# A change to a kernel

A Trainium2 kernel in raw Bass. Each change is traced through the code before it is run; then its result is given, and at the end why.

## The inputs

From the reference program:

~~~python
D_MODEL = 1024
BATCH = 1
SEQ = 512
DEPTH = 2
GRID_W = 64
CTX_LEN = 256
HEAD_DIM = 64
ROPE_THETA = 10000.0
Q_BLOCK = 128
RMS_EPS = 1e-6
H_A = 8
NOPE_A = 64
ROPE_A = 32
V_A = 64
Q_LORA = 384
KV_LORA = 256
H_B = 8
KV_B = 2
G_B = H_B // KV_B
AB_IN = Q_LORA + KV_LORA + ROPE_A + H_B * HEAD_DIM + 2 * KV_B * HEAD_DIM
AB_OUT = H_A * V_A + H_B * HEAD_DIM
H_C = 16
WIN_R = 8
WIN_C = 16
C_WIDTH = H_C * HEAD_DIM
N_GROUPS = 4
EXPERTS_PER_GROUP = 8
N_EXPERTS = N_GROUPS * EXPERTS_PER_GROUP
TOP_K = 2
D_EXPERT = 512
MOE_BLOCK = 128
N_EVEN = (DEPTH + 1) // 2
N_ODD = DEPTH // 2
RET_HEADS = 4
RET_HEAD_DIM = 128
RET_CHUNK = 128
DSA_HEADS = 8
DSA_HEAD_DIM = 64
DSA_PATTERNS = ((128, 1), (512, 4), (2048, 16))
DSA_BLOCK = 128
T5_BUCKETS = 32
T5_MAX_DIST = 2048
MLSTM_HEADS = 4
MLSTM_HEAD_DIM = 256
MLSTM_CHUNK = 128
MLSTM_CONV = 4
D_FF = 2816
FFN_CONV = 3
LN_EPS = 1e-5
DEEPNORM_ALPHA = (2.0 * DEPTH) ** 0.25
DEEPNORM_BETA = (8.0 * DEPTH) ** -0.25
N_ODD_2 = DEPTH // 2
def setup_inputs(seed=0):
    out = dict(first_inputs(seed))
    for name, value in second_inputs(seed + 1).items():
        if name != "x":
            out[name + "_2"] = value
    return out
def setup_inputs(seed=0):
    import zlib
    import numpy as np
    out = dict(_drawn_inputs(seed))
    spreads = {}
    factors = {'norm_mix': 2.919,
     'mla_q_norm': 5.634,
     'mla_kv_norm': 3.095,
     'gqa_q_norm': 6.619,
     'gqa_k_norm': 6.248,
     'na_rpb': 8.0,
     'moe_b_rg': 8.0,
     'moe_b_re': 4.073,
     'rel_bias_2': 6.45,
     'odd_conv_w_2': 5.348,
     'ffn_conv_b_2': 8.0}
    for name, (base, spread) in spreads.items():
        noise = np.random.default_rng([zlib.crc32(name.encode()), seed]).standard_normal(out[name].shape)
        drawn = base * np.exp(spread * noise) if base else spread * noise
        out[name] = __import__('jax').numpy.asarray(drawn.astype(out[name].dtype))
    for name, factor in factors.items():
        out[name] = (out[name] * factor).astype(out[name].dtype)
    return out
~~~

## The kernel

This version passes the check below. Parts that the changes do not touch are left out, as marked.

~~~python
import math
from contextlib import ExitStack
import numpy as np
import concourse.bass as bass
from concourse import mybir
F32 = mybir.dt.float32
F32R = mybir.dt.float32r
I32 = mybir.dt.int32
ACT = mybir.ActivationFunctionType
ALU = mybir.AluOpType
AX = mybir.AxisListType
PART = 128
BANK = 512
D = 1024
DC = D // PART
CTX, SEQ = 256, 512
TOK = CTX + SEQ
CTX_T, SEQ_T, TOK_T = CTX // PART, SEQ // PART, TOK // PART
# ... lines 19 to 21 left out
ROWS = SEQ // GRID_W
H_A, NOPE_A, ROPE_A, V_A, Q_LORA, KV_LORA = 8, 64, 32, 64, 384, 256
QK_A = NOPE_A + ROPE_A
H_B, KV_B, HEAD = 8, 2, 64
# ... lines 26 to 28 left out
QUERY_COLS = WIN_C
# ... lines 30 to 32 left out
N_GROUPS, PER_GROUP, N_EXPERTS, D_EXPERT = 4, 8, 32, 512
EC = D_EXPERT // PART
SLOTS, SMALL = 64, 32
RET_H, RET_D = 4, 128
# ... lines 37 to 41 left out
FC = D_FF // PART
# ... lines 43 to 46 left out
QUADS, PAIR = PART // QUAD, 2 * QUAD
NORM_GK = H_B // 2
NORM_CQ, NORM_CKV = NORM_GK + 1, NORM_GK + 2
# ... lines 50 to 59 left out
    at = {}
    for b, entries in enumerate(PARAM_BLOCKS):
        r = 0
        for name, rows in entries:
# ... lines 64 to 144 left out
class NormJob:
    def __init__(self, n, src, dst, gain, bias, size, by_column=False):
        self.n, self.src, self.dst, self.gain, self.bias, self.inv_n, self.by_column = n, src, dst, gain, bias, 1.0 / size, by_column
class Load:
    def __init__(self, slot, source, ring, after):
        self.slot, self.source, self.ring, self.after = slot, source, ring, after
class Ready:
    def __init__(self, ahead):
        self.ahead, self.ring, self.after = ahead, None, None
class Product:
    def __init__(self, operands, shape, take, load, engine, finish):
        self.operands, self.shape, self.take, self.load, self.engine, self.finish = operands, shape, take, load, engine, finish
class Ahead:
    def __init__(self, P, pieces, into=None):
        if into is None:
            P.ahead_loads += len(pieces)
        self.pieces, self.into = pieces, P.ahead_in if into is None else into
        self.arrived = 16 * (P.ahead_loads if into is None else len(pieces))
# ... lines 163 to 167 left out
class FirstSlab:
    PARTS = 2
    def __init__(self, nc, P, first, tiles, sem):
        self.nc, self.P, self.first = nc, P, first
        self.hi, self.lo = tiles
        self.rounded, self.split = sem("first_rounded"), sem("first_split")
        self.made = False
# ... lines 175 to 188 left out
class Link:
    def __init__(self, eng, sem):
        self.eng, self.sem, self.n = eng, sem, 0
# ... lines 192 to 195 left out
def scope(nc, ctx, tag):
    sems = []
    def release():
        for s in sems:
            nc.gpsimd.sem_clear(s)
            nc.release_semaphore(s)
    ctx.callback(release)
    def sb(name, shape, dt=F32):
        return ctx.enter_context(nc.sbuf_tensor(f"{tag}_{name}", shape, dt))
    def ps(name, shape):
        return ctx.enter_context(nc.psum_tensor(f"{tag}_{name}", shape, F32))
    def sem(name):
        sems.append(nc.alloc_semaphore(f"{tag}_{name}"))
        return sems[-1]
    return sb, ps, sem
def load_stage(nc, A, K, P, ada):
    with ExitStack() as ctx:
        sb, ps, sem = scope(nc, ctx, "load")
        tokens = sb("tokens", [PART, TOK_T, D])
        rows = sb("rows", [PART, len(PARAM_BLOCKS), PART])
        turned = [ps(f"turned{n}", [PART, 4, PART]) for n in range(4)]
# ... lines 217 to 225 left out
            for name, tile in (("ident", P.ident), ("ones", P.ones), ("pick", P.pick)):
# ... lines 227 to 306 left out
class Conditioning:
    GROUP = 4 * BANK
    GROUPS = DEPTH * 6 * D // (4 * BANK)
    def __init__(self, nc, A, P):
        self.nc, self.A, self.P = nc, A, P
        self.used, self.copied, self.turned, self.biased, self.scaled = (
            nc.alloc_semaphore("ada_" + n) for n in ("used", "copied", "turned", "biased", "scaled"))
        self.slot, self.into, self.arrival, self.reuses = {}, {}, {}, {}
    def place(self, tag, slots, units):
        into = [self.nc.alloc_semaphore(f"ada_{tag}{n}") for n in range(len(slots))]
# ... lines 317 to 321 left out
        self.banks = ExitStack()
        self.rows = sb("rows", [PART, BANK])
# ... lines 324 to 334 left out
    def multiply(self, pe, u):
        g, c = divmod(u, DC)
        pe.wait_ge(self.into[u], self.arrival[u])
        if c == 0 and g >= 2:
            pe.wait_ge(self.copied, g - 1)
        for q in range(4):
            self.nc.tensor.matmul(self.acc[g % 2][q * QUAD:(q + 1) * QUAD, :], self.P.cond[:, c, :],
                                  self.slot[u][:, q * BANK:(q + 1) * BANK], start=c == 0, stop=c == DC - 1).then_inc(self.used, 1)
    def copy(self, act, g):
        act.wait_ge(self.used, 4 * DC * (g + 1))
        if g >= 1:
            act.wait_ge(self.turned, g)
        self.nc.scalar.activation(self.rows[:], self.acc[g % 2][:], ACT.Copy).then_inc(self.copied, 1)
# ... lines 348 to 354 left out
    def bias(self, dve, g):
        l, part = divmod(g, 3)
        P, V, n = self.P, self.nc.vector, self.GROUP // PART
        at = P.col["b_ada"] + g * n
# ... lines 359 to 363 left out
        if part != 1:
            which, name, sc = ((0, "norm_mix", 1), None, (1, "norm_ffn", 4))[part]
# ... lines 366 to 369 left out
class Beside:
    def __init__(self, ada, fetched, units, done):
        self.ada, self.fetched, self.units, self.done = ada, fetched, units, done
# ... lines 373 to 386 left out
class FirstGroup:
    def __init__(self, nc, P, ada, sem):
        self.nc, self.P, self.ada, self.gained = nc, P, ada, sem
# ... lines 390 to 395 left out
    def vector(self, dve):
        P = self.P
        at = P.col["gqa_q_norm"]
        self.nc.vector.tensor_scalar(P.gq_gain[:], P.cols[:, at:at + 1], HEAD ** -0.5, None, ALU.mult).then_inc(self.gained, 1)
        self.ada.bias(dve, 0)
        dve.wait_ge(self.ada.scaled, 1)
class QuadRows:
    def __init__(self, nc, n):
        self.nc, self.m = nc, n // QUADS
# ... lines 405 to 408 left out
    def spread(self, out, pick, rows, into):
        for h in range(2):
            group = slice(h * PAIR, (h + 1) * PAIR)
            for i in range(2):
                last = self.nc.tensor.matmul(out[:, h, i * self.m:(i + 1) * self.m], pick[group, i, :], rows[group, :], start=True, stop=True)
# ... lines 414 to 420 stand in the diff
        quads = [QuadRows(nc, j.n) for j in jobs]
        at = np.cumsum([0] + [j.n // QUADS for j in jobs]).tolist()
        cols = [slice(a, b) for a, b in zip(at, at[1:])]
        squares = [squares_in[:, :, 0:j.n] if squares_in is not None and n == len(jobs) - 1 else sb(f"squares{n}", [PART, C, j.n])
                   for n, j in enumerate(jobs)]
        root = sb("root", [PART, n_tok // QUADS])
        total = ps("total", [PART, BANK])
        spread = ps("spread", [PART, 2, BANK])
        by_half = [spread[:, :, 2 * a:2 * b] for a, b in zip(at, at[1:])]
# ... lines 430 to 434 left out
        summed, rooted, inverted, root_spread = sem("summed"), sem("rooted"), sem("inverted"), sem("root_spread")
        scaled, shifted = sem("scaled"), sem("shifted")
# ... lines 437 to 454 left out
        def _(act):
            for n, j in enumerate(jobs):
                for c, src in enumerate(j.src):
                    if on_dve[c]:
                        continue
                    if center:
                        act.wait_ge(centered, n * C + c + 1)
                    nc.scalar.activation(squares[n][:, c, :], j.dst[c] if center else src, ACT.Square).then_inc(by_act, 1)
            act.wait_ge(summed, 1)
# ... lines 464 to 469 stand in the diff
                        act.wait_ge(scaled, n * C + c + 1)
                        src = dst
                        if j.by_column:
                            src = squares[n][:, c, :].rearrange("p (a j m) -> p a j m", a=ROWS, m=QUERY_COLS)
                            dst = dst.rearrange("p (j a m) -> p a j m", a=ROWS, m=QUERY_COLS)
                        nc.scalar.activation(dst, src, ACT.Identity, bias=j.bias[c]).then_inc(shifted, 1)
# ... lines 476 to 479 left out
        def _(pe):
            if center:
# ... lines 482 to 486 left out
                for n in steps:
                    quads[n].spread(mean_by_half[n], P.pick, mean_rows[:, cols[n]], mean_out)
            for n, j in enumerate(jobs):
                for c in range(C):
                    if on_dve[c]:
                        pe.wait_ge(by_dve, n * n_dve + on_dve[:c].count(True) + 1)
# ... lines 493 to 502 stand in the diff
                for n in steps:
                    beside.tensor(pe, n)
        @block.vector
        def _(dve):
            V = nc.vector
            if center:
                dve.wait_ge(mean_ready, 1)
                V.tensor_scalar(mean_rows[:], mean[:, 0:n_tok // QUADS], -inv_n, None, ALU.mult).then_inc(mean_taken, 1)
                dve.wait_ge(mean_out, 2 * len(jobs))
                for n, j in enumerate(jobs):
                    for c, src in enumerate(j.src):
                        V.tensor_tensor(halves(j.dst[c]), halves(src), mean_by_half[n], ALU.add).then_inc(centered, 1)
            for n, j in enumerate(jobs):
# ... lines 516 to 521 stand in the diff
                dve.wait_ge(by_act, n_act * len(jobs))
# ... lines 523 to 528 stand in the diff
                                           ALU.mult, ALU.mult).then_inc(scaled, 1)
            if beside is not None:
                for n in steps:
                    beside.vector(dve, n)
class LatNorm:
    def __init__(self, nc, P, gain, bias, eps, center):
        self.nc, self.P, self.gain, self.bias, self.eps, self.center = nc, P, gain, bias, eps, center
        self.quads, self.m = QuadRows(nc, SEQ), SEQ // QUADS
        self.x = [P.x[:, c, LAT] for c in range(DC)]
        self.squares = [P.h[:, c, 0:SEQ] for c in range(DC)]
        self.root, self.mean_rows = (P.h[:, n, SEQ:SEQ + self.m] for n in range(2))
        self.on_dve = [not center and c % 3 == 1 for c in range(DC)]
    def place(self, sem, single, pair):
        self.total, self.spread = single[:, 0:self.m], pair[:, :, 0:2 * self.m]
        self.table_loaded, self.mean_ready, self.mean_taken, self.mean_out, self.centered = (
            sem("norm_" + n) for n in ("table_loaded", "mean_ready", "mean_taken", "mean_out", "centered"))
        self.by_act, self.by_dve, self.summed, self.rooted, self.inverted, self.root_spread = (
            sem("norm_" + n) for n in ("by_act", "by_dve", "summed", "rooted", "inverted", "root_spread"))
        self.scaled, self.shifted = sem("norm_scaled"), sem("norm_shifted")
# ... lines 548 to 565 left out
    def scalar(self, act):
        eps = self.P.eps[:, self.eps:self.eps + 1]
# ... lines 568 to 576 left out
        self.nc.scalar.activation(self.root, self.total, ACT.Sqrt, scale=1.0 / D, bias=eps).then_inc(self.rooted, 1)
    def vector(self, dve):
        V = self.nc.vector
# ... lines 580 to 592 left out
    def scale(self, dve, c):
        x = halves(self.x[c])
        self.nc.vector.scalar_tensor_tensor(x, x, self.gain(c), self.spread, ALU.mult, ALU.mult).then_inc(self.scaled, 1)
# ... lines 596 to 604 left out
    def shift(self, act, c, split):
        if self.bias is not None:
            act.wait_ge(split, c + 1)
            self.nc.scalar.activation(self.x[c], self.x[c], ACT.Identity, bias=self.bias(c)).then_inc(self.shifted, 1)
NORM_LAG = 2
def latent_norm_stage(nc, P, K, tag, parts, eps, ahead, beside):
    n_tok, RING = TOK, 3
    m = n_tok // QUADS
    with ExitStack() as ctx:
        sb, ps, sem = scope(nc, ctx, tag)
# ... lines 615 to 619 left out
        spread = [ps(f"spread{n}", [PART, 2, BANK]) for n in range(2)]
        consts_in, pick_in, by_act, by_dve, added = sem("consts_in"), sem("pick_in"), sem("by_act"), sem("by_dve"), sem("added")
        rooted, inverted, spread_ready, scaled = sem("rooted"), sem("inverted"), sem("spread_ready"), sem("scaled")
# ... lines 623 to 669 left out
def modulate_jobs(P, l, which, spans, by_column=False):
    return [NormJob(
        n=t.stop - t.start,
        src=[P.x[:, c, t] for c in range(DC)],
        dst=[P.h[:, c, t] for c in range(DC)],
        gain=[P.scale[:, l, which, c, w:w + 1] for c in range(DC)],
        bias=[P.mod[:, l, 3 * which * DC + c, w:w + 1] for c in range(DC)],
        size=D,
        by_column=by_column and t == LAT,
    ) for t, w in spans]
# ... lines 680 to 684 left out
class SplitProduct:
    def __init__(self, slab, operands, shape, take, engine=None, finish=None):
        self.slab, self.operands, self.shape, self.take, self.engine, self.finish = slab, operands, shape, take, engine, finish
def split_stage(nc, P, tag, x, slabs, products, first, engines=("act", "dve"), banks=8, beside=None, slab=None, later=None, norm=None, lead=1, then=None):
    n_x = x.shape[-1]
    with ExitStack() as ctx:
        sb, ps, sem = scope(nc, ctx, tag)
# ... lines 692 to 694 left out
        bank = [ps(f"bank{b}", [PART, BANK]) for b in range(banks)]
# ... lines 696 to 698 left out
        ready, step, finished = sem("ready"), sem("step"), sem("finished")
        taken = {e: sem(f"taken_{e}") for e in engines}
# ... lines 701 to 742 left out
        def _(pe):
# ... lines 744 to 777 left out
            for n, p in enumerate(products):
# ... lines 779 to 785 left out
                parts = parts_of(p)
# ... lines 787 to 879 left out
def half_slabs(P, w, first=0):
# ... lines 881 to 887 left out
def feature_slab(nc, products, slab, dst, spans, scale=None, func=None):
# ... lines 889 to 899 left out
def product_stage(nc, P, tag, loads, products, engines=("act", "dve"), banks=8, ahead=None, beside=None):
    with ExitStack() as ctx:
        sb, ps, sem = scope(nc, ctx, tag)
        bank = [ps(f"bank{b}", [PART, BANK]) for b in range(banks)]
        rings = sorted({ld.ring for ld in loads if ld.ring is not None})
        loaded = {r: sem(f"loaded{r}") for r in rings}
        ready = sem("ready")
        taken = {e: sem(f"taken_{e}") for e in engines}
# ... lines 908 to 973 left out
def copy_to(nc, dst, scale=None):
# ... lines 975 to 995 left out
def product(operands, shape, take, load=0, engine=None, finish=None):
# ... lines 997 to 1002 left out
    def __init__(self, P, K, kinds, sb, into):
        self.swap = {"swap_" + n: sb("swap_" + n, list(K["swap_" + n].shape)) for n in kinds}
        self.table = {"rope_" + n: sb("rope_" + n, [PART, 2, SEQ]) for n in kinds}
        Ahead.__init__(self, P, [(t[:], K[n]) for n, t in (self.swap | self.table).items()], into)
def rope_stage(nc, P, tag, tables, items, spread, beside, distances):
    with ExitStack() as ctx:
        sb, ps, sem = scope(nc, ctx, tag)
        swap, table = tables.swap, tables.table
        turned = [ps(f"turned{n}", [PART, BANK]) for n in range(2)]
        by_cos = [sb(f"by_cos{n}", [PART, BANK]) for n in range(2)]
        by_sin = [sb(f"by_sin{n}", [PART, BANK]) for n in range(2)]
        swapped, parts, rotated, copied = sem("swapped"), sem("parts"), sem("rotated"), sem("copied")
# ... lines 1015 to 1054 left out
    def __init__(self, q, k, v, keys, at, first, out, bias=None, wide=0, tables=None):
        self.q, self.k, self.v, self.keys, self.at, self.first, self.out = q, k, v, keys, at, first, out
        self.bias, self.wide, self.tables = bias, wide, tables
        self.chunks = keys // PART
def grouped(tiles, make, out):
    return [make(t, t == 0, out if t == tiles - 1 else None) for t in range(tiles)]
def attention_stage(nc, P, tag, turns, ahead=None, tables=None, store=None, also=None, windows=None, rows=None):
    PIECE = 4
    N = len(turns)
    most = max(t.keys for t in turns)
    banks = -(-most // BANK)
    biased = turns[0].bias is not None
    LEAD = 2 if biased and banks == 1 else 1
    RING = LEAD + banks
    pieces = [-(-2 * t.chunks // PIECE) for t in turns]
    before = [sum(pieces[:k]) for k in range(N + 1)]
    group = [sum(t.first for t in turns[:k + 1]) - 1 for k in range(N)]
# ... lines 1072 to 1075 left out
    with ExitStack() as ctx:
        sb, ps, sem = scope(nc, ctx, tag)
# ... lines 1078 to 1083 left out
        turned = [ps(f"turned{n}", [PART, PIECE, PART]) for n in range(RING)]
# ... lines 1085 to 1158 left out
        def _(act):
            def exponent(k, s):
# ... lines 1161 to 1164 left out
                src = (raised if biased else scores)[k % LEAD][s]
# ... lines 1166 to 1249 left out
def latent_mixer(nc, A, K, P, first, ahead, ada):
    with ExitStack() as ctx:
        sb, _, _ = scope(nc, ctx, "l0")
# ... lines 1253 to 1256 left out
        QC, KVC = Q_LORA // PART, KV_LORA // PART
# ... lines 1258 to 1260 left out
        spans = wide(TOK)
        with ExitStack() as wide_in:
# ... lines 1263 to 1279 left out
            early, late = units[0:2], units[2:]
# ... lines 1281 to 1289 left out
        with ExitStack() as low:
# ... lines 1291 to 1301 left out
            parts = [(NORM_CQ, cq[:, c, :], col("mla_q_norm")(c)) for c in range(QC)]
# ... lines 1303 to 1307 left out
            tables = RopeTables(P, K, ("a", "b"), lambda *a: up.enter_context(nc.sbuf_tensor("rope_" + a[0], a[1], F32)), sem("tables_in"))
# ... lines 1309 to 1333 left out
            spread = [(kr[NOPE_A:QK_A, :], ka[NOPE_A:QK_A, h, :]) for h in range(H_A)]
# ... lines 1335 to 1337 left out
        P.o = P.h
# ... lines 1339 to 1351 left out
        sb, _, sem = scope(nc, ctx, "l0w")
# ... lines 1353 to 1362 left out
def out_stage(nc, P, tag, slabs, o, spans, take, first, then=None):
    products = []
    for j in range(DC):
        slab, at = divmod(j * PART, HALF_SLAB)
# ... lines 1367 to 1369 left out
    split_stage(nc, P, tag, o, slabs, products, first, engines=("dve",), then=then)
FIXED = 2
PIECES, WIDE_PIECES = 6, 4
PIECE = 4 * D_EXPERT
class Visit:
    def __init__(self, rank, number, small):
        self.rank, self.number, self.small = rank, number, small
class ExpertPlan:
    RING = 18
    OWN = 13
    def __init__(self, n_tok):
        last = N_EXPERTS - FIXED
# ... lines 1382 to 1392 left out
        ranks = list(range(last, N_EXPERTS))
# ... lines 1394 to 1423 left out
        self.at = {piece: n for n, piece in enumerate(self.order)}
        self.slot, self.nth, self.after = [], [], []
# ... lines 1426 to 1435 left out
class ExpertWeights:
    def __init__(self, nc, A, P, l, plan, sb, sem):
        self.nc, self.A, self.l, self.plan = nc, A, l, plan
        self.raw = [sb(f"raw{n}", [PART, PIECE])[:] for n in range(plan.OWN - 1)]
        self.raw += [P.h[:].rearrange("p c n -> p (c n)")[:, n * PIECE:(n + 1) * PIECE] for n in range(3)]
        self.raw += [P.ahead[:].rearrange("p c n -> p (c n)")[:, n * PIECE:(n + 1) * PIECE] for n in range(2)]
        self.late = sb("late", [PART, PIECE])[:]
        self.raw.append(self.late)
        self.raw_in = [sem(f"raw_in{n}") for n in range(plan.RING)]
# ... lines 1445 to 1459 left out
class RouteInputs:
    LOGITS = N_GROUPS + N_EXPERTS
    def __init__(self, A, K, l, plan, weights, sb, sem):
        self.A, self.K, self.l, self.plan, self.weights = A, K, l, plan, weights
        self.w_route = sb("w_route", [PART, DC, self.LOGITS])
        self.b_route = sb("b_route", [PART, self.LOGITS])
        self.earlier, self.count, self.slot = (sb(n, [PART, PART]) for n in ("earlier", "count", "slot"))
        self.token, self.tie, self.number = sb("token", [PART, TOK_T]), sb("tie", [PART, N_EXPERTS]), sb("number", [PART, 1])
        self.half_row, self.quarter_row = sb("half_row", [PART, plan.main]), sb("quarter_row", [PART, plan.main])
        self.w_in, self.consts_in = sem("w_in"), sem("consts_in")
        self.n_consts = 16 * 10
    def start(self, sp):
        sp.dma_start(self.w_route[:, :, 0:N_GROUPS], rows_of(self.A["moe_w_rg"][self.l])).then_inc(self.w_in, 16)
        sp.dma_start(self.w_route[:, :, N_GROUPS:], rows_of(self.A["moe_w_re"][self.l])).then_inc(self.w_in, 16)
        sp.dma_start(self.b_route[:, 0:N_GROUPS], self.A["moe_b_rg"][self.l:self.l + 1, :].to_broadcast([PART, N_GROUPS])).then_inc(self.consts_in, 16)
        sp.dma_start(self.b_route[:, N_GROUPS:], self.A["moe_b_re"][self.l:self.l + 1, :].to_broadcast([PART, N_EXPERTS])).then_inc(self.consts_in, 16)
        for name, t in (("earlier", self.earlier), ("count", self.count), ("slot", self.slot), ("token", self.token),
                        ("tie", self.tie), ("number", self.number)):
            sp.dma_start(t[:], self.K[name]).then_inc(self.consts_in, 16)
        for name, t in (("half_row", self.half_row), ("quarter_row", self.quarter_row)):
# ... lines 1480 to 1485 stand in the diff
    plan = ExpertPlan(n_tok)
    EXTRA, BLOCKS, MAIN, N = plan.extra, plan.blocks, plan.main, plan.count
    AHEAD, LAST = FIXED * PIECES, N_EXPERTS - FIXED
    PAIRS = -(-N // 2)
# ... lines 1490 to 1496 stand in the diff
        slot_token = sb("slot_token", [PART, BLOCKS], I32)
        row_of = sb("row_of", [PART, NT, 2], I32)
        weight = sb("weight", [PART, NT, 2])
# ... lines 1500 to 1507 left out
        def gather(rows, tokens, into):
            nc.gpsimd.indirect_dma_start(rows, None, P.h_dram[0:n_tok, :], bass.IndirectOffsetOnAxis(ap=tokens, axis=0),
                                         bounds_check=n_tok - 1, oob_is_err=False).then_inc(into, 16)
# ... lines 1511 to 1516 left out
        def half(s):
            return slice(s % 2 * SLOTS, s % 2 * SLOTS + slots(s))
        def slots(s):
            return SMALL if plan.visits[s].small else SLOTS
        def gathers_until(m):
# ... lines 1522 to 1528 stand in the diff
            HIDDEN, COLUMNS = DC * PART, EC * SLOTS
            feats0, hidden0 = sb("feats0", [PART, DC * PART]), sb("hidden0", [PART, D_EXPERT])
            second = sb("second", [PART, HIDDEN + D_EXPERT])
            outputs = sb("outputs", [PART, 2 * (COLUMNS + BANK)])
            feats = [t.rearrange("p (c n) -> p c n", c=DC) for t in (feats0[:], second[:, 0:HIDDEN])]
            hidden = [hidden0[:], second[:, HIDDEN:]]
            columns = [outputs[:, n * COLUMNS:(n + 1) * COLUMNS].rearrange("p (c n) -> p c n", c=EC) for n in range(2)]
            result = [outputs[:, 2 * COLUMNS + n * BANK:2 * COLUMNS + (n + 1) * BANK] for n in range(2)]
            feats_ps = ps("feats_ps", [PART, DC, PART])
# ... lines 1538 to 1545 stand in the diff
            def turn_rows(n):
                by_chunk = rows_in[n][:].rearrange("t (c p) -> t c p", c=DC)
                for c in range(DC):
                    last = nc.tensor.transpose(feats_ps[:, c, :], by_chunk[:, c, :], P.ident[:])
# ... lines 1550 to 1601 left out
            RING, HALF = 3, DC // 2
# ... lines 1603 to 1613 left out
            def passing(name):
                passed_by.append(nc.alloc_semaphore(f"{tag}r_{name}"))
                return passed_by[-1]
            def release_passed():
                for p in passed_by:
# ... lines 1619 to 1626 stand in the diff
                size = math.prod(shape)
                flat = tile[:, at:at + size]
                if len(shape) == 1:
                    return flat, at + size
# ... lines 1631 to 1642 stand in the diff
            extra_of, at = carve(outputs, at, N_EXPERTS)
            passed, at = carve(outputs, at, 2 * NT, plan.most - 1)
            match, at = carve(outputs, at, N_EXPERTS)
            match = match[0:N_EXPERTS, :]
            token_in_block, _ = carve(outputs, 0, 2, NT, BLOCKS)
            chosen, at = carve(second, 0, 2, NT, N_EXPERTS)
# ... lines 1649 to 1651 left out
            slot_hot, _ = carve(second, 0, 2, NT, PART)
            ended, _ = carve(second, 0, EXTRA, N_EXPERTS)
            larger, _ = carve(feats0, 0, N_EXPERTS, N_EXPERTS)
            filled, at = carve(hidden0, 0, N_EXPERTS, plan.most)
            key, at = carve(hidden0, at, N_EXPERTS)
            place_of, at = carve(hidden0, at, N_EXPERTS)
# ... lines 1658 to 1665 stand in the diff
            extras_known = sem("extras_known")
            top = sb("top", [PART, 3, NT])
            index = sb("index", [PART, 3, NT])
# ... lines 1669 to 1672 left out
            rank, turn, place, block_of, own, room_of, past_of, over, scaled = (
# ... lines 1674 to 1728 left out
            def _(pool):
# ... lines 1730 to 1768 left out
                with pool.Fori(0, EXTRA) as i:
                    with pool.If(extras > i):
                        nc.gpsimd.tensor_copy(token_now[:], slot_token[0:SLOTS, bass.ds(i + MAIN, 1)]).then_inc(x_index, 1)
# ... lines 1772 to 1780 left out
                for t in range(NT):
                    if t >= RING:
                        pool.wait_ge(mix_ready, t - RING + 1)
                    for j in range(2):
                        nc.gpsimd.indirect_dma_start(picked[t % RING][j], None, P.y_dram[0:BLOCKS * SLOTS, :],
# ... lines 1786 to 1808 stand in the diff
                        last = nc.tensor.transpose(turned[t % 2][:, c * PART:(c + 1) * PART], P.h[:, c, at:at + PART], P.ident[:])
                    last.then_inc(turned_ready, 1)
                for t in range(IN_AHEAD):
                    row(t)
                pe.wait_ge(chosen_ready, 1)
                pe.wait_ge(inputs.consts_in, inputs.n_consts)
# ... lines 1815 to 1839 left out
                def rows(m):
                    pe.wait_ge(gathered[m % 2], 16 * gathers_until(m))
                    pe.wait_ge(feats_taken, m)
                    turn_rows(m % 2).then_inc(feats_ready, 1)
# ... lines 1844 to 1904 left out
            def _(act):
                def row(t):
                    act.wait_ge(turned_ready, t + 1)
                    if t > IN_AHEAD:
                        act.wait_ge(rows_zeroed, 2)
                    nc.scalar.activation(row_places[t].rearrange("t (c p) -> t c p", c=DC), turned[t % 2].rearrange("t (p c) -> t c p", c=DC),
# ... lines 1911 to 1918 stand in the diff
                nc.scalar.activation(group_exp[:], group_exp[:], ACT.Exp).then_inc(group_expd, 1)
                for t in range(2, IN_AHEAD):
                    row(t)
# ... lines 1922 to 1925 left out
                def take_feats(m):
                    act.wait_ge(feats_ready, m + 1)
                    nc.scalar.activation(feats[m % 2][:], feats_ps[:], ACT.Copy).then_inc(feats_taken, 1)
                def take_columns(s):
                    act.wait_ge(columns_ready, s + 1)
                    if plan.visits[s].small:
                        for part, rows in enumerate((LOW, HIGH)):
                            nc.scalar.activation(columns[s % 2][rows, :, FEW], columns_ps[LOW, :, part * SMALL:(part + 1) * SMALL],
                                                 ACT.Copy).then_inc(columns_taken, 1)
                    else:
                        nc.scalar.activation(columns[s % 2][:], columns_ps[:], ACT.Copy).then_inc(columns_taken, 1)
# ... lines 1937 to 1962 left out
                with act.Fori(0, EXTRA) as i:
                    with act.If(extras > i):
# ... lines 1965 to 1969 left out
                        nc.scalar.activation(columns[0][:], columns_ps[:], ACT.Copy).then_inc(x_act, 1)
                        act.wait_ge(x_result, i + 1)
                        nc.scalar.activation(hidden[1], result_ps[0][:], ACT.Copy).then_inc(x_act, 1)
                for t in range(NT):
# ... lines 1974 to 1976 left out
                    nc.scalar.activation(mixed[t % 2], picked[t % RING][0], ACT.Identity, scale=weight[:, t, 0:1]).then_inc(mix_halved, 1)
            @block.vector
            def _(dve):
# ... lines 1980 to 1984 left out
                def first_largest(values, n, m, hot):
                    numbers = count[:, 0:n].unsqueeze(1).to_broadcast([PART, NT, n])
                    tmp = work[:, 0, :, 0:n]
                    link(V.tensor_reduce(top[:, m, :], values, AX.X, ALU.max))
                    link(V.tensor_tensor(tmp, values, over_last(top[:, m, :], n), ALU.not_equal))
# ... lines 1990 to 2003 stand in the diff
                link(V.tensor_scalar(group_hot[:], group_hot[:], -1.0, -MASKED, ALU.add, ALU.mult))
                link(V.tensor_tensor(open_e[:].rearrange("p t (g e) -> p t g e", g=N_GROUPS),
                                     experts.rearrange("p t (g e) -> p t g e", g=N_GROUPS),
                                     group_hot[:].unsqueeze(3).to_broadcast([PART, NT, N_GROUPS, PER_GROUP]), ALU.add))
# ... lines 2008 to 2138 left out
class WindowRows:
    LAST, PER = GRID_W - 1, 16
    def __init__(self, nc, A, K, P, sb, sem):
        self.nc, self.A, self.K, self.P = nc, A, K, P
        self.n_rows = H_C * REL_R // 2
        self.biases = sb("window_biases", [self.n_rows, 2, 2 * GRID_W - 1])
        self.outside = sb("window_outside", [self.n_rows, GRID_W, GRID_W])
        self.made = [sb(f"window_made{n}", [self.n_rows, self.PER, KEY_COLS]) for n in range(2)]
        self.cleared, self.ins, self.ready = sem("window_cleared"), sem("window_ins"), sem("window_ready")
        self.stored = [sem(f"window_stored{n}") for n in range(2)]
    def fetch(self, sp):
        sp.wait_ge(self.cleared, 1)
        at = self.LAST - REL_C // 2
# ... lines 2152 to 2169 left out
        P, R = self.P, self.n_rows
# ... lines 2171 to 2177 left out
class WindowTables:
    FIRST = 4
    def __init__(self, P, sb, sem):
        self.P = P
        self.first = sb("first", [PART, COLUMN_TILES, self.FIRST, WIN_R * KEY_COLS])
        self.rest = None
        self.first_in = sem("first_in")
        self.rest_in = [sem(f"rest_in{j}") for j in range(COLUMN_TILES)]
    def read(self, sp, table, heads, into):
        rows = self.P.w_dram.rearrange("w a (h r) c -> w h a r c", r=REL_R)
# ... lines 2188 to 2204 left out
class WindowValues:
    def __init__(self, nc, K, v, mixed, ends, sb, sem):
        self.nc, self.K, self.v, self.mixed, self.ends = nc, K, v, mixed, ends
        self.sides = sb("sides", [PART, 2])
        self.sides_in, self.left_ready, self.ready = sem("sides_in"), sem("left_ready"), sem("values_ready")
        self.made = 0
# ... lines 2211 to 2219 left out
        V, slab = self.nc.vector, self.ends.index(n)
# ... lines 2221 to 2229 left out
def neighbourhood_attention(nc, P, tag, q, k, values, tables, ahead):
    N = H_C // 2 * COLUMN_TILES
    CHUNKS = (CTX + WIN_R * KEY_COLS) // PART
    KEYS = CHUNKS * PART
    RING = 3
    with ExitStack() as ctx:
        sb, ps, sem = scope(nc, ctx, tag)
# ... lines 2237 to 2241 left out
        turned = [ps(f"turned{n}", [PART, CHUNKS, PART]) for n in range(RING)]
# ... lines 2243 to 2365 left out
        sb, _, sem = scope(nc, ctx, "na")
# ... lines 2367 to 2389 left out
        sb, _, sem = scope(nc, ctx, "na_tab")
# ... lines 2391 to 2409 left out
    at = P.col["norm_final"]
# ... lines 2411 to 2417 left out
class Distances:
    SPAN = SEQ + PART
    def __init__(self, nc, A, K, P, sb):
        self.nc, self.A, self.K, self.P = nc, A, K, P
        self.rows = sb("distance_rows", [DSA_H, self.SPAN])
# ... lines 2423 to 2425 left out
        self.ins, self.ready, self.made = sem("distance_ins"), sem("distance_ready"), sem("distance_made")
# ... lines 2427 to 2439 left out
        P = self.P
# ... lines 2441 to 2443 left out
class Retention:
    STEPS = (((0, 0),), ((1, 0), (3, 3 * PART)), ((2, 0),))
    VALUES, SCORES, HEADS = 2 * RET_H, 3 * RET_H, 2
    def __init__(self, nc, K, P, sb, ps, sem, q, k, v, g, y, decay):
        self.nc, self.K, self.P, self.q, self.k, self.v, self.g, self.y, self.decay = nc, K, P, q, k, v, g, y, decay
# ... lines 2449 to 2455 left out
        self.bank = [self.pair[:, n, :] for n in range(2)]
        self.acc, self.norm = ps("side_acc", [PART, BANK]), ps("side_norm", [PART, BANK])
        self.tables_in, self.decay_in = sem("tables_in"), sem("decay_in")
        self.swapped, self.turned, self.rotated = sem("swapped"), sem("turned"), sem("rotated")
        self.summed, self.centered = sem("summed"), sem("centered")
        self.scored, self.weighed, self.acc_ready, self.y_taken, self.squared = (
            sem(n) for n in ("r_scored", "weighed", "acc_ready", "y_taken", "squared"))
        self.totalled, self.rooted, self.inverted, self.spread, self.scaled, self.gated = (
            sem(n) for n in ("totalled", "rooted", "inverted", "spread", "scaled", "gated"))
# ... lines 2465 to 2482 left out
        at = self.step_of(n, self.SCORES)
# ... lines 2484 to 2494 left out
        at = self.step_of(n, self.SCORES + 2)
# ... lines 2496 to 2522 left out
        V, j = self.nc.vector, n - 3
# ... lines 2524 to 2534 left out
        group, at = divmod(n - self.VALUES - SEQ_T, SEQ_T)
# ... lines 2536 to 2545 left out
        at = self.step_of(n, self.SCORES + 1)
# ... lines 2547 to 2598 left out
class DistanceTables:
    def __init__(self, P, sem, table):
        self.P, self.table = P, table
        self.table_in = [sem(f"table_in{i}") for i in range(DSA_H // 2)]
    def read(self, sp, heads):
        SPAN = Distances.SPAN
# ... lines 2605 to 2609 left out
        sb, _, _ = scope(nc, ctx, "even")
# ... lines 2611 to 2625 left out
        _, _, sem = scope(nc, ctx, "even_d")
# ... lines 2627 to 2647 left out
        at = P.col["odd_conv_w_2"] + (ML_CONV - 1 - back) * n_chunks + c
# ... lines 2649 to 2658 left out
    def __init__(self, nc, A, K, ident, sb, ps, sem, rows, key_log, minus_top, floor):
        self.nc, self.A, self.K, self.ident = nc, A, K, ident
        self.key_log, self.minus_top, self.floor = key_log, minus_top, floor
        (self.raw_i, self.raw_f, self.log_f, self.minus, self.low, self.tail, self.run, self.u, self.g, self.f_g,
         self.ones, self.row) = (rows[:, n, :] for n in range(12))
        self.bias_i, self.bias_f = sb("bias_i", [ML_H, 1]), sb("bias_f", [ML_H, 1])
        self.pair = ps("spread", [PART, 2, BANK])
        self.spread = [self.pair[:, n, :] for n in range(2)]
        self.turned = self.spread[0][:, 0:SEQ_T * ML_H].rearrange("p (t h) -> p t h", h=ML_H)
        (self.ins, self.step, self.tail_ready, self.tail_done, self.gates_ready, self.turned_ready, self.spread_ready,
         self.taken_u, self.taken_top, self.taken_floor) = (sem(n) for n in (
             "ins", "gate_step", "tail_ready", "tail_done", "gates_ready", "turned_ready", "spread_ready", "taken_u", "taken_top", "taken_floor"))
# ... lines 2671 to 2949 left out
            def multiply(s):
                for n, out in enumerate((gate_ps, up_ps)):
                    for k, (lhs_t, rhs) in enumerate(operands(s, n)):
                        last = nc.tensor.matmul(out[s][:], lhs_t, rhs, start=k == 0, stop=k == 3 * DC - 1)
                last.then_inc(acc_ready, 1)
# ... lines 2955 to 3137 left out
    def __init__(self, col):
        self.col = col
# ... lines 3140 to 3238 left out
~~~

## The check

Each version is built for the chip and then run in the instruction-level simulator with its race detector on. The run must end, and the outputs must be finite and agree with the reference within bounds. A version can fail by a data race, a semaphore race, a deadlock, NaN or inf, wrong values, a read of memory that it has not written, or a refusal by the build. The simulator fills memory that was never written with NaN and refuses most reads of bytes that still belong to an earlier tile.

## Change 1, to the kernel above

~~~diff
--- before.py
+++ after.py
@@ -414,7 +414,7 @@
             last.then_inc(into, 1)
 def halves(x):
     return x.rearrange("p (h m) -> p h m", h=2)
-def norm_stage(nc, P, tag, jobs, eps, center=False, ahead=None, beside=None, group=None, squares_in=None, slab=None):
+def norm_stage(nc, P, tag, jobs, eps, center=False, ahead=None, beside=None, group=None, squares_in=None, slab=None, logits=None):
     C, n_tok = DC, sum(j.n for j in jobs)
     with ExitStack() as ctx:
         sb, ps, sem = scope(nc, ctx, tag)
@@ -464,6 +464,8 @@
             nc.scalar.activation(root[:], total[:, 0:n_tok // QUADS], ACT.Sqrt, scale=inv_n, bias=P.eps[:, eps:eps + 1]).then_inc(rooted, 1)
             if group is not None:
                 group.scalar(act)
+            if logits is not None:
+                logits.copy(act, jobs)
             for n, j in enumerate(jobs):
                 if j.bias is not None:
                     for c, dst in enumerate(j.dst):
@@ -493,10 +495,15 @@
                     else:
                         pe.wait_ge(by_act, n * n_act + on_dve[:c].count(False) + 1)
                     last = quads[n].add(total[:, cols[n]], P.ones[:, 0:QUAD], squares[n][:, c, :], c == 0, c == C - 1)
-            last.then_inc(summed, 1)
+                    if n == len(jobs) - 1 and c == C - 1:
+                        last.then_inc(summed, 1)
+                    if logits is not None and n == len(jobs) - 1:
+                        logits.multiply(pe, c, jobs)
             pe.wait_ge(inverted, 1)
             for n in steps:
                 quads[n].spread(by_half[n], P.pick, root[:, cols[n]], root_spread)
+            if logits is not None:
+                logits.shift(pe)
             if group is not None:
                 group.tensor(pe)
             if beside is not None:
@@ -516,6 +523,8 @@
                 for c, src in enumerate(j.src):
                     if on_dve[c]:
                         V.tensor_tensor(squares[n][:, c, :], src, src, ALU.mult).then_inc(by_dve, 1)
+            if logits is not None:
+                logits.fold(dve)
             dve.wait_ge(rooted, 1)
             V.reciprocal(root[:], root[:]).then_inc(inverted, 1)
             if center:
@@ -523,6 +532,8 @@
             dve.wait_ge(root_spread, 2 * len(jobs))
             if group is not None:
                 group.vector(dve)
+            if logits is not None:
+                logits.scale(dve, spread[:, :, 0:2 * at[-1]])
             for n, j in enumerate(jobs):
                 for c, src in enumerate(j.src):
                     V.scalar_tensor_tensor(halves(squares[n][:, c, :] if j.by_column else j.dst[c]), halves(j.dst[c] if center else src), j.gain[c], by_half[n],
@@ -1480,6 +1491,54 @@
             sp.dma_start(t[:], self.K[name][:, 0:self.plan.main]).then_inc(self.consts_in, 16)
         for n in range(FIXED * PIECES):
             self.weights.fetch(sp, n, self.plan.order[n][0] - N_EXPERTS + FIXED)
+class EarlyLogits:
+    TURN = 64
+    def __init__(self, nc, P, l, inputs, which, sb, banks, scaled, sem):
+        self.nc, self.P, self.l, self.inputs, self.which = nc, P, l, inputs, which
+        self.N, self.W = scaled.shape[-1], RouteInputs.LOGITS
+        self.banks, self.scaled = banks, scaled
+        self.offsets = banks[0][:, BANK - 2 * self.W:].rearrange("p (w n) -> p w n", w=2)
+        self.gained, self.shifted = (sb(n, [PART, 2, DC, self.W]) for n in ("route_gained", "route_shifted"))
+        self.folded, self.ready, self.copied, self.offset_ready, self.taken = (
+            sem(n) for n in ("route_folded", "route_ready", "route_copied", "route_offset", "route_scaled"))
+    def rows(self, h):
+        return slice(h * self.TURN, h * self.TURN + self.W)
+    def fold(self, dve):
+        P, w_route = self.P, self.inputs.w_route
+        dve.wait_ge(self.inputs.w_in, 2 * 16)
+        for w in self.which:
+            for out, by in ((self.gained, P.scale[:, self.l, 1, :, w]), (self.shifted, P.mod[:, self.l, 3 * DC:4 * DC, w])):
+                self.nc.vector.tensor_tensor(out[:, w], w_route[:], by.unsqueeze(2).to_broadcast([PART, DC, self.W]), ALU.mult).then_inc(self.folded, 1)
+    def multiply(self, pe, c, jobs):
+        if c == 0:
+            pe.wait_ge(self.folded, 2 * len(self.which))
+        for bank, j, w in zip(self.banks, jobs, self.which):
+            n = j.n // 2
+            for h in range(2):
+                last = self.nc.tensor.matmul(bank[self.rows(h), 0:n], self.gained[:, w, c, :], j.src[c][:, h * n:(h + 1) * n],
+                                             start=c == 0, stop=c == DC - 1)
+        if c == DC - 1:
+            last.then_inc(self.ready, 1)
+    def shift(self, pe):
+        pe.wait_ge(self.copied, 2 * len(self.which))
+        for w in self.which:
+            for c in range(DC):
+                last = self.nc.tensor.matmul(self.offsets[:, w, :], self.P.ones[:], self.shifted[:, w, c, :], start=c == 0, stop=c == DC - 1)
+        last.then_inc(self.offset_ready, 1)
+    def scale(self, dve, by_half):
+        dve.wait_ge(self.copied, 2 * len(self.which))
+        for h in range(2):
+            rows = self.rows(h)
+            self.nc.vector.tensor_tensor(self.scaled[rows, :], self.scaled[rows, :], by_half[rows, h, :], ALU.mult).then_inc(self.taken, 1)
+    def copy(self, act, jobs):
+        act.wait_ge(self.ready, 1)
+        at = 0
+        for bank, j in zip(self.banks, jobs):
+            n = j.n // 2
+            for h in range(2):
+                rows = self.rows(h)
+                self.nc.scalar.activation(self.scaled[rows, at:at + n], bank[rows, 0:n], ACT.Copy).then_inc(self.copied, 1)
+            at += n
 def expert_stage(nc, A, K, P, l, first_tok, spans):
     n_tok = TOK - first_tok
     NT = n_tok // PART
@@ -1490,7 +1549,8 @@
     LOGITS = RouteInputs.LOGITS
     tag = f"moe{l}"
     with ExitStack() as ctx:
-        sb, _, sem = scope(nc, ctx, tag)
+        sb, ps, sem = scope(nc, ctx, tag)
+        route_bank, columns_bank = ps("route", [PART, BANK]), ps("columns_ps", [PART, BANK])
         weights = ExpertWeights(nc, A, P, l, plan, sb, sem)
         inputs = RouteInputs(A, K, l, plan, weights, sb, sem)
         raw = weights.raw
@@ -1522,7 +1582,14 @@
             return sum(len(visits_of(n)) for n in range(m % 2, m + 1, 2) if n)
         def chosen_expert(rank):
             return rank - LAST if rank >= LAST else nc.sync.value_load(order[rank:rank + 1, 0:1], min_val=0, max_val=N_EXPERTS - 1)
-        norm_stage(nc, P, f"ffn{l}", modulate_jobs(P, l, 1, spans), 0, ahead=inputs, squares_in=P.ahead)
+        IN_AHEAD = 4
+        h_rows = P.ahead[:].rearrange("p (n a) b -> p n (a b)", n=IN_AHEAD)
+        part_tok = n_tok // 2
+        logits_t = h_rows[:, IN_AHEAD - 1, 0:part_tok]
+        with ExitStack() as early:
+            sb, _, sem = scope(nc, early, tag + "l")
+            early_logits = EarlyLogits(nc, P, l, inputs, [w for _, w in spans], sb, (columns_bank, route_bank)[-len(spans):], logits_t, sem)
+            norm_stage(nc, P, f"ffn{l}", modulate_jobs(P, l, 1, spans), 0, ahead=inputs, squares_in=P.ahead, logits=early_logits)
         with ExitStack() as ctx:
             sb, ps, sem = scope(nc, ctx, tag + "b")
             LOW, HIGH = slice(0, SLOTS), slice(SLOTS, PART)
@@ -1538,8 +1605,8 @@
             both_wide = ps("wide_ps", [PART, 2 * D_EXPERT])
             wide_ps = [both_wide[:, n * D_EXPERT:(n + 1) * D_EXPERT] for n in range(2)]
             result_ps = [ps(f"result_ps{n}", [PART, BANK]) for n in range(2)]
-            slot_ps = ps("slot_ps", [PART, BANK])[:, 0:BLOCKS]
-            columns_ps = ps("columns_ps", [PART, EC, SLOTS])
+            slot_ps = route_bank[:, 0:BLOCKS]
+            columns_ps = columns_bank[:, 0:EC * SLOTS].rearrange("p (c n) -> p c n", c=EC)
             used, feats_ready, feats_taken = sem("used"), sem("feats_ready"), sem("feats_taken")
             silu_ready, hidden_ready = sem("silu_ready"), sem("hidden_ready")
             columns_ready, columns_taken, result_copied = sem("columns_ready"), sem("columns_taken"), sem("result_copied")
@@ -1619,8 +1686,6 @@
                     nc.release_semaphore(p)
             ctx.callback(release_passed)
             w_route, b_route, earlier, count, token = inputs.w_route, inputs.b_route, inputs.earlier, inputs.count, inputs.token
-            IN_AHEAD = 4
-            h_rows = P.ahead[:].rearrange("p (n a) b -> p n (a b)", n=IN_AHEAD)
             row_places = [*(h_rows[:, n, :] for n in range(IN_AHEAD)), weights.late[:, D:2 * D], rows_in[1][:]][:NT]
             turned = [feats_ps[:].rearrange("p c n -> p (c n)"), both_wide[:]]
             def carve(tile, at, *shape):
@@ -1631,12 +1696,8 @@
                 if len(shape) == 2:
                     return flat.rearrange("p (a b) -> p a b", a=shape[0]), at + size
                 return flat.rearrange("p (a b c) -> p a b c", a=shape[0], b=shape[1]), at + size
-            TURN = 64
-            part_tok = n_tok // 2
-            logits_t_ps = turned[0][:, 0:part_tok]
             logits_ps = [turned[1][:, h * BANK:h * BANK + NT // 2 * LOGITS].rearrange("p (t n) -> p t n", t=NT // 2) for h in range(2)]
-            logits_t, at = carve(outputs, 0, part_tok)
-            ranks, at = carve(outputs, at, NT, N_EXPERTS)
+            ranks, at = carve(outputs, 0, NT, N_EXPERTS)
             before, at = carve(outputs, at, NT + 1, N_EXPERTS)
             logits, at = carve(outputs, at, NT, LOGITS)
             needed, at = carve(outputs, at, N_EXPERTS)
@@ -1658,8 +1719,10 @@
             room, at = carve(hidden0, at, N_EXPERTS)
             past, at = carve(hidden0, at, N_EXPERTS)
             first_hot, _ = carve(weights.late, 0, NT * FIXED, SLOTS)
-            logits_t_ready, logits_t_act, logits_t_dve, logits_taken = (
-                passing(n) for n in ("logits_t_ready", "logits_t_act", "logits_t_dve", "logits_taken"))
+            offsets_ready, logits_taken = passing("offsets_ready"), passing("logits_taken")
+            offsets = sb("offsets", [PART, 2, LOGITS])
+            in_half = [[(0, 1, h, 1), (1, 2, 2 + 2 * h, 0)] if n_tok == TOK else [(0, 2, 2 * h, 0)] for h in range(2)]
+            n_parts = sum(len(parts) for parts in in_half)
             rank_ps, count_ps = (bank[:, 0:NT * N_EXPERTS].rearrange("p (t n) -> p t n", n=N_EXPERTS) for bank in result_ps)
             first_place = sb("first_place", [PART, NT, FIXED])
             first_made = passing("first_made")
@@ -1786,23 +1849,15 @@
                                                      bass.IndirectOffsetOnAxis(ap=row_of[:, t, j:j + 1], axis=0)).then_inc(picked_in[t % RING], 16)
             @block.tensor
             def _(pe):
-                pe.wait_ge(inputs.w_in, 2 * 16)
-                for c in range(DC):
-                    for h in range(2):
-                        at = first_tok + h * part_tok
-                        last = nc.tensor.matmul(logits_t_ps[h * TURN:h * TURN + LOGITS, :], w_route[:, c, :], P.h[:, c, at:at + part_tok],
-                                                start=c == 0, stop=c == DC - 1)
-                last.then_inc(logits_t_ready, 1)
-                for h, taken in enumerate((logits_t_act, logits_t_dve)):
-                    pe.wait_ge(taken, 1)
-                    rows = slice(h * TURN, h * TURN + LOGITS)
-                    for t in range(NT // 2):
-                        last = nc.tensor.transpose(logits_ps[h][:, t, :], logits_t[rows, t * PART:(t + 1) * PART], P.ident[rows, rows])
+                for h in range(2):
+                    rows = early_logits.rows(h)
+                    for i in range(NT // 2):
+                        last = nc.tensor.transpose(logits_ps[h][:, i, :], logits_t[rows, i * PART:(i + 1) * PART], P.ident[rows, rows])
                     last.then_inc(logits_ready, 1)
                 def row(t):
                     at = first_tok + t * PART
                     if t == 1:
-                        pe.wait_ge(logits_taken, 2)
+                        pe.wait_ge(logits_taken, n_parts)
                     if t >= 2:
                         pe.wait_ge(rows_act, t - 1)
                     for c in range(DC):
@@ -1911,8 +1966,6 @@
                                          ACT.Copy).then_inc(rows_act, 1)
                     act.wait_ge(rows_act, t + 1)
                     act.dma_start(P.h_dram[t * PART:(t + 1) * PART, :], row_places[t]).then_inc(rows_out[t], 16)
-                act.wait_ge(logits_t_ready, 1)
-                nc.scalar.activation(logits_t[0:LOGITS, :], logits_t_ps[0:LOGITS, :], ACT.Copy).then_inc(logits_t_act, 1)
                 row(0)
                 row(1)
                 act.wait_ge(group_ready, 1)
@@ -1990,14 +2043,16 @@
                     link(V.scalar_tensor_tensor(tmp, tmp, float(PART), numbers, ALU.mult, ALU.add))
                     link(V.tensor_reduce(index[:, m, :], tmp, AX.X, ALU.min))
                     link(V.tensor_tensor(hot, numbers, over_last(index[:, m, :], n), ALU.is_equal))
-                dve.wait_ge(logits_t_ready, 1)
-                V.tensor_copy(logits_t[TURN:TURN + LOGITS, :], logits_t_ps[TURN:TURN + LOGITS, :]).then_inc(logits_t_dve, 1)
                 dve.wait_ge(inputs.consts_in, inputs.n_consts)
+                for _, w in spans:
+                    V.tensor_tensor(offsets[:, w, :], early_logits.offsets[:, w, :], b_route[:], ALU.add).then_inc(offsets_ready, 1)
+                dve.wait_ge(offsets_ready, len(spans))
                 for h in range(2):
                     dve.wait_ge(logits_ready, h + 1)
-                    V.tensor_tensor(logits[:, h * (NT // 2):(h + 1) * (NT // 2)], logits_ps[h],
-                                    b_route[:].unsqueeze(1).to_broadcast([PART, NT // 2, LOGITS]), ALU.add).then_inc(logits_taken, 1)
-                dve.wait_ge(logits_taken, 2)
+                    for i, n, t, w in in_half[h]:
+                        V.tensor_tensor(logits[:, t:t + n], logits_ps[h][:, i:i + n, :],
+                                        offsets[:, w:w + 1, :].to_broadcast([PART, n, LOGITS]), ALU.add).then_inc(logits_taken, 1)
+                dve.wait_ge(logits_taken, n_parts)
                 groups, experts = logits[:, :, 0:N_GROUPS], logits[:, :, N_GROUPS:]
                 first_largest(groups, N_GROUPS, 2, group_hot[:])
                 V.tensor_tensor(group_exp[:], groups, over_last(top[:, 2, :], N_GROUPS), ALU.subtract).then_inc(group_ready, 1)
~~~

### Trace

1. Hunks in order.
- `norm_stage` gains `logits=None`.
- ACT: `logits.copy` after the Sqrt; reads `banks`, writes `scaled`, semaphores `ready`, `copied`.
- PE: `summed` moves into the loop; `logits.multiply` on each chunk of the last job; `logits.shift` after the spreads.
- DVE: `logits.fold` after the squares; `logits.scale` after `root_spread`.
- New class `EarlyLogits`: SBUF `gained`, `shifted` [128,2,8,36]; `offsets` in the last 72 columns of `banks[0]`; five semaphores.
- `expert_stage`: two PSUM tensors, `route_bank` and `columns_bank`; `logits_t` moves to `h_rows[:, 3, 0:part_tok]` inside `P.ahead`; new scope `early`.
- `slot_ps` and `columns_ps` become views of those banks.
- `outputs` loses `logits_t`; SBUF `offsets`, `in_half`, `n_parts`, `offsets_ready` are new.
- PE, ACT and DVE lose the old logits matmuls and copies; DVE adds `offsets` per token tile.

2. Sizes. W = 36. Layer with context: n_tok 768, NT 6, part_tok 384, jobs of n = 256 and 512 (last job taken as the latent one), banks (columns, route). Latent only: n_tok 512, NT 4, part_tok 256, `[-1:]` gives `route_bank`. The definition of `spans` is left out; `in_half` uses w = 1 for context and w = 0 for latent, and `which` is read from `spans` itself.

3. PSUM space. The norm stage shows `total` (1 bank), `spread` (2), plus the 2 new banks: 5, and any mean tensors in lines 430 to 434, which are left out. The "b" scope holds `feats_ps` 2, `wide_ps` 2, `result_ps` 2, and now the outer 2 in place of `slot_ps` and `columns_ps`: 8 of 8. The old `columns_ps` was 256 columns; the new one is 512 columns, a whole bank, and the sum is 8 × 2 KiB = 16 KiB.

4. Does `logits_t` overlap the squares? `squares_in=P.ahead`, and the last job uses `P.ahead[:, :, 0:512]`. `ExpertWeights` cuts two pieces of 2048 from `P.ahead`, and `h_rows` holds four rows of D = 1024, so `P.ahead` is 4096 floats, [128, 8, 512]. `h_rows[:, 3, 0:384]` is flat 3072 to 3456: chunk 6 of the squares. They overlap. The reader of chunk 6 is the PE `add` at c = 6. The first writer is `copy`, after `act.wait_ge(self.ready, 1)` and after `act.wait_ge(summed, 1)`; `summed` sits on the c = 7 add, `ready` on the last multiply at c = 7. The Trainium skill, "TensorE: Matmul & The Clock Gate", states that matmuls start and end in program order. The add also waited for the square's writer through `by_act` or `by_dve`. With `by_column` false here, nothing rewrites the squares later, so the overlap is ordered.

5. Accumulation in `multiply`. Per chunk and bank: h = 0 writes partitions 0 to 35, h = 1 writes 64 to 99, both `start=c == 0`. The Trainium skill, "PSUM — Partial Sum Buffer", states that a first matmul clears the bits of its bank only on the quadrants it writes: 0 and 1 for h = 0, 2 and 3 for h = 1. The groups are independent. The interleaved adds go to `total`, another bank. Columns: 128 and 256, within 512. Both operands start at partition 0, K = 128.

6. Inputs of `multiply`. `fold` waits `w_in` ≥ 32, the two `w_route` DMAs, issued by `inputs.start` through `ahead=inputs` (the call is left out). Two spans give 4 increments of `folded`; PE waits 2·2 = 4. `j.src` is `P.x`, only read in this stage since `dst` is `P.h`. `fold` precedes `dve.wait_ge(rooted, 1)` and follows the DVE squares, so PE's wait at c = 0 holds up `summed` only until `fold` ends; `fold` depends on a DMA alone. Both inputs of each `fold` op are SBUF from partition 0.

7. Chain for a cycle. PE: adds, multiply, `inverted`, spreads, `copied` ≥ 4, shift. ACT: Sqrt, `ready`, four copies, `scaled`. DVE: `rooted`, reciprocal, `root_spread`, `copied` ≥ 4, scale, then `scaled`. `copied` needs only `ready`, which precedes PE's wait on `inverted`. Counts: 2 banks × 2 = 4, or 1 × 2 = 2 against 2·1. Every wait is met.

8. `shift` against the copies. It writes all 128 partitions, columns 440 to 512 of `banks[0]`, after `copied` is full, so ACT has left the bank. w groups run one after the other: the second `start` clears bits after the first group's c = 7 and leaves its data. Output per matmul is 36 columns; `ones` sums over features, giving shift·W on every partition. `offset_ready` and `taken` have no waiter in the printed lines; their consumers sit in the next block, and the stage relies on the block end, as `scope` does for its clears. The block's opening lines are left out.

9. Layout for `scale`. `cols` = 0:64, 64:192, so `at[-1]` = 192 and `spread[:, :, 0:384]` matches N = 384; `by_half[0]` is 0:128, `by_half[1]` 128:384. `copy` puts job 0 at 0:128 and job 1 at 128:384, half h on rows(h). `halves(x)` pairs half h with tokens h·n/2 onward, the same split as `multiply`. Latent only: `at[-1]` = 128, 256 columns. One SBUF input and one PSUM input, both starting at partition 0 or 64; the spread output covers all partitions. The rows read were written by the copies, under `copied`. DVE reads `spread` after `root_spread`, while PE's `shift` writes a different bank.

10. Token mapping. h = 0: i = 0 is tokens 0 to 127 (tile 0), i = 1, 2 are latent 0 to 255 (tiles 2, 3). h = 1: tile 1, then tiles 4, 5. `in_half` gives (0,1,h,1) and (1,2,2+2h,0): equal. `n_parts` = 4, or 2 with tiles 0,1 and 2,3. The value is rstd·(x·gain·W) + shift·W + b, which equals h·W + b.

11. `row(3)` writes `h_rows[:, 3, :]` over `logits_t`. ACT waits `turned_ready` ≥ 4, incremented by a transpose issued after the logits transposes on PE, so the reads have ended. `row(0)` writes `feats_ps`; the removed `logits_t_act`/`logits_t_dve` waits guarded only the old use of that bank. `row(1)` overwrites `both_wide` after `logits_taken` ≥ `n_parts`. The removed `w_in` wait on PE has no remaining PE reader of `w_route`. If `raw` pieces in `P.ahead` are fetched, their waits are left out; they already had to follow the `h_rows` use.

12. DVE's read of `early_logits.offsets` against later PE writes. With context it lies in `columns_bank`, otherwise in `route_bank`. DVE then waits `offsets_ready` before any `logits_taken`, and PE waits `logits_taken` in `row(1)` before reaching the expert work that writes `columns_ps` and `slot_ps`; those writes are in lines left out but follow `chosen_ready`. `offsets[:, w]` is written for each w in `spans` and read only at those w. `b_route` is covered by `consts_in`.

13. Weighing. No fault is certain in the printed lines. The riskiest new access is the ACT copy into `P.ahead` chunk 6 over the squares, closed by `act.wait_ge(self.ready, 1)`. Remaining exposure: SBUF growth of 2304 bytes in the norm stage (2 × 576 × 4 = 4608 for both tiles, correcting the single-tile figure), and a routing flip from changed rounding. The forecast is a pass.

Verdict before the run: it passes the check (chance of passing: 77 in 100).

### Result

The version passed the check. It also gave the right result on a Trainium2 chip.

## Why change 1 passed

A near version failed with a data race:

~~~text
PsumBankConflict: PSUM bank conflict (core 0): PE WRITE(moe0_columns_ps) and the earlier Activation READ(moe0_columns_ps) both use PSUM bank 1, partitions 0-31, and nothing orders them: the earlier instruction is Activation instruction #363 and engine PE is only synchronized with Activation instructions through #362.
Prior Instruction I-5950 : ACT Activation wait:S[moe0l_route_ready]>=1 out=[dt.float32@all_ahead_set+3072:[[4096, 36], [1, 128]]] in=[dt.float32@moe0_columns_ps_set:[[512, 36], [1, 128]], 0, 1, 0] func=ActivationFunctionType.Copy  update:S[moe0l_route_copied]++1
[cut]
~~~

From that version to this one:

~~~diff
--- before.py
+++ after.py
@@ -1521,4 +1521,5 @@
             last.then_inc(self.ready, 1)
     def shift(self, pe):
+        pe.wait_ge(self.copied, 2 * len(self.which))
         for w in self.which:
             for c in range(DC):
@@ -2044,6 +2045,7 @@
                     link(V.tensor_tensor(hot, numbers, over_last(index[:, m, :], n), ALU.is_equal))
                 dve.wait_ge(inputs.consts_in, inputs.n_consts)
-                V.tensor_tensor(offsets[:], early_logits.offsets, b_route[:].unsqueeze(1).to_broadcast([PART, 2, LOGITS]), ALU.add).then_inc(offsets_ready, 1)
-                dve.wait_ge(offsets_ready, 1)
+                for _, w in spans:
+                    V.tensor_tensor(offsets[:, w, :], early_logits.offsets[:, w, :], b_route[:], ALU.add).then_inc(offsets_ready, 1)
+                dve.wait_ge(offsets_ready, len(spans))
                 for h in range(2):
                     dve.wait_ge(logits_ready, h + 1)
~~~

The weakest place is `banks[0]`, used twice in the norm stage: ACT copies the logits out of `bank[rows, 0:n]`, and `shift` writes `self.offsets`, columns 440 to 512 of the same bank, on all 128 partitions. With two spans that bank is `columns_bank`.

The columns are disjoint (0 to 128 against 440 to 512), but that does not help. The Trainium skill, "PSUM — Partial Sum Buffer", states that two engines on one bank and quadrant collide even at different addresses, with an error status and wrong data.

The line that keeps it right is `pe.wait_ge(self.copied, 2 * len(self.which))` at the head of `shift`: 4 with two spans, 2 with one, the full number of copies.

The near version lacks that line. The second hunk changes a DVE read in the next block and touches neither instruction of the pair that the message reports. Its message names an ACT Copy, I-5950, that waits on `route_ready`, reads 36 partitions by 128 columns of `moe0_columns_ps` and increments `route_copied`: the first copy of `copy`. PE was synchronized with ACT only through #362, likely the Sqrt, reached through `rooted` and `inverted`; the copy is #363. The PE instruction is cut from the message; it is likely the first matmul of `shift`, since `multiply` precedes `ready`. The near version on a chip: not run.

The trace in hindsight. Step 8 decided it: `shift` writes `banks[0]` only "after `copied` is full", with the counts 4 and 2 from step 7. Step 13 ranked the copy over the squares as riskiest; the near version failed at step 8's access instead. The message's offset 3072 into `all_ahead` and row pitch 4096 confirm step 4. Step 11 is false in its "only": the removed `logits_t_act` and `logits_t_dve` waits also ordered the transposes that read `logits_t` after the copies that wrote it; now PE's wait on `copied` in `shift` orders them after the ACT copies, and their order after DVE's writes in `scale` rests on the end of the norm stage's block.

Steps 2, 3, 6, 8, 11 and 12 rested on left-out lines: `spans`, the mean tensors, the `inputs.start` call, ordering at the block end for `offset_ready` and `taken`, the `raw` fetch waits, and the later writes to `columns_ps` and `slot_ps`. The pass settles these, the SBUF growth and the routing flip for the inputs run.

To carry over. When a change puts a second matmul output into spare columns of a PSUM bank that another engine is still copying out, check that PE waits for the full count of those copies before its first write. Disjoint columns in the same bank and quadrant do not separate the two accesses.
